# A change to a kernel

A Trainium2 kernel in raw Bass. Each change is traced through the code before it is run; then its result is given, and at the end why.

## The inputs

From the reference program:

~~~python
D_MODEL = 1024
BATCH = 1
SEQ = 1024
DEPTH = 1
DEC_BATCH = 8
DEC_SEQ = 8
PAST_LEN = 4096
PAGE_SIZE = 128
D_MIX = D_MODEL
D_ATTN = D_MIX // 2
D_CONV = D_MIX - D_ATTN
HEAD_DIM = 64
N_HEADS = D_ATTN // HEAD_DIM
N_IDX_HEADS = 8
IDX_DIM = 32
TOPK_MAX = 256
CONV_WIDTH = 3
D_FF = 4 * D_MODEL
N_BUCKETS = 32
MAX_DISTANCE = 128
Q_BLOCK = 128
EPS = 1e-6
ATTN_SCALE = HEAD_DIM ** -0.5
INDEX_SCALE = (IDX_DIM ** -0.5) * (N_IDX_HEADS ** -0.5)
SPLITS = (D_ATTN, D_ATTN, D_ATTN,
          N_IDX_HEADS * IDX_DIM, IDX_DIM,
          N_IDX_HEADS,
          D_CONV, D_CONV, D_CONV)
D_IN = sum(SPLITS)
kernel_name = "hymba_dsa_shortconv_decode_step"
_drawn_inputs = setup_inputs
def setup_inputs(seed: int = 0) -> dict:
    key = jax.random.key(seed)
    ks = jax.random.split(key, 20)
    n_pages = PAST_LEN // PAGE_SIZE
    in_use = DEC_BATCH * n_pages
    n_phys = in_use + max(1, in_use // 4)
    f32 = jnp.float32
    nrm = lambda k, shape, s=1.0: (jax.random.normal(k, shape, f32) * s)
    page_table = jax.random.permutation(ks[0], n_phys)[:in_use].reshape(DEC_BATCH, n_pages).astype(jnp.int32)
    return {
        "x_prompt": nrm(ks[1], (BATCH, SEQ, D_MODEL)),
        "x_sample": nrm(ks[2], (DEC_BATCH, DEC_SEQ, D_MODEL)),
        "cache_k": nrm(ks[3], (DEPTH, n_phys, PAGE_SIZE, N_HEADS, HEAD_DIM)),
        "cache_v": nrm(ks[4], (DEPTH, n_phys, PAGE_SIZE, N_HEADS, HEAD_DIM)),
        "cache_kidx": nrm(ks[5], (DEPTH, n_phys, PAGE_SIZE, IDX_DIM)),
        "state_conv": nrm(ks[6], (DEPTH, DEC_BATCH, CONV_WIDTH - 1, D_CONV)),
        "page_table": page_table,
        "rel_bias": nrm(ks[7], (N_BUCKETS, N_HEADS), 0.5),
        "g_mix": 1.0 + nrm(ks[8], (DEPTH, D_MODEL), 0.01),
        "w_in": nrm(ks[9], (DEPTH, D_MODEL, D_IN), D_MODEL ** -0.5),
        "conv_w": nrm(ks[10], (DEPTH, CONV_WIDTH, D_CONV), CONV_WIDTH ** -0.5),
        "w_out": nrm(ks[11], (DEPTH, D_MIX, D_MODEL), D_MIX ** -0.5),
        "g_mlp": 1.0 + nrm(ks[12], (DEPTH, D_MODEL), 0.01),
        "w_up": nrm(ks[13], (DEPTH, D_MODEL, D_FF), D_MODEL ** -0.5),
        "w_down": nrm(ks[14], (DEPTH, D_FF, D_MODEL), D_FF ** -0.5),
        "g_final": 1.0 + nrm(ks[15], (D_MODEL,), 0.01),
    }
def setup_inputs(seed=0):
    import zlib
    import numpy as np
    out = dict(_drawn_inputs(seed))
    spreads = {}
    factors = {}
    for name, (base, spread) in spreads.items():
        noise = np.random.default_rng([zlib.crc32(name.encode()), seed]).standard_normal(out[name].shape)
        drawn = base * np.exp(spread * noise) if base else spread * noise
        out[name] = __import__('jax').numpy.asarray(drawn.astype(out[name].dtype))
    for name, factor in factors.items():
        out[name] = (out[name] * factor).astype(out[name].dtype)
    return out
~~~

## The kernel

This version passes the check below. Parts that the changes do not touch are left out, as marked.

~~~python
from contextlib import ExitStack
import numpy as np
import concourse.bass as bass
from concourse import mybir
from concourse.alu_op_type import AluOpType as ALU
ACT = mybir.ActivationFunctionType
F32 = mybir.dt.float32
F32R = mybir.dt.float32r
I32 = mybir.dt.int32
BF16 = mybir.dt.bfloat16
U16 = mybir.dt.uint16
U8 = mybir.dt.uint8
AX = mybir.AxisListType.X
ds = bass.ds
P = 128
D = 1024
KT = D // P
SEQ = 1024
NB = SEQ // P
DB, DS = 8, 8
SMP = DB * DS
TOK = SEQ + SMP
PAST, PAGE = 4096, 128
NPG = PAST // PAGE
NPAIR = NPG // 2
H, HD = 8, 64
IH, ID = 8, 32
DA = H * HD
DC = D - DA
FF = 4 * D
TOPK = 256
NBUCK, MAXDIST = 32, 128
EPS = 1e-6
SCALE_Q = HD ** -0.5
SCALE_I = (ID ** -0.5) * (IH ** -0.5)
NEG = -1e30
LOW = -3.4028234663852886e38
TILES = [(t * P, min(P, TOK - t * P)) for t in range((TOK + P - 1) // P)]
NT = len(TILES)
CH = [(0, 384), (384, 384), (768, TOK - 768)]
CW = 384
C_Q, C_K, C_V, C_QI = 0, DA, 2 * DA, 3 * DA
C_KI = C_QI + IH * ID
C_BG = C_KI + ID + IH
C_CG, C_H = C_BG + DC, C_BG + 2 * DC
NIDX = ID + IH
DIN = C_H + DC
FIRST = TOPK // P
SEGW = [(i + 1) * P for i in range(FIRST, NB)]
NEWC = 2 * NPG * P // 4
SEGW.append(NEWC + SMP)
NSEG = len(SEGW)
SEGO = [sum(SEGW[:s]) for s in range(NSEG)]
SMPSEG = NSEG - 1
SCW = sum(SEGW)
TIEBITS = 13
R_GMIX, R_GMLP, R_GFIN, R_CW, R_ST = 0, KT, 2 * KT, 3 * KT, 3 * KT + 3 * (DC // P)
NROWS = R_ST + DB * 2 * (DC // P)
XW, LIMIT = KT * TOK, 52712
SBUF_BASE = 16512
K_ID, K_ONE, K_PAIR, K_M01, K_NF, K_CAUS, K_SQ = 0, 128, 256, 384, 448, 512, 768
KW = 776
# ... lines 63 to 81 left out
    def bucket(dist):
        n = np.maximum(dist, 0)
        half = NBUCK // 2
        nf = np.maximum(n, 1).astype(np.float32)
        large = half + (np.log(nf / np.float32(half)) / np.float32(math.log(MAXDIST / half))
                        * np.float32(NBUCK - half)).astype(np.int32)
        return np.where(n < half, n, np.minimum(large, NBUCK - 1))
# ... lines 89 to 114 left out
UNITS = []
# ... lines 116 to 132 left out
NFIRST = next(u for u, x in enumerate(UNITS) if x[0] == "v")
UPOS = {(k, x): u for u, (k, x, _) in enumerate(UNITS)}
UCNT = []
# ... lines 136 to 139 left out
NPB = 6
LAST_OF_SLAB = {2: ("k", NT - 1), 3: ("q", (3, 2)), 4: ("bg", (0, 2)), 5: ("bg", (1, 2))}
VLAG = 10
LGN = NB * H
NSTEP = LGN + VLAG + 1
NTILE = DB * NPAIR
STEP_MAX = {H * (b + 1): b for b in range(DB)}
STEP_SUM = {H * (b + 1) + 2: b for b in range(DB)}
STEP_OUT = {H * (b + 1) + VLAG: b for b in range(DB)}
QKN, _q = [], 0
for _s in range(NSTEP):
    _q += _s < LGN or _s in STEP_OUT
    QKN.append(_q)
STEP_ROW = {H * (i + 1) + 1: i for i in range(NB)}
STEP_TURN = {H * (i + 1) + 2: i for i in range(NB)}
def build(nc, a, outs):
    ctx = ExitStack()
    with ctx:
        def sem(name):
            return ctx.enter_context(nc.semaphore(name))
        def at(name, lo, n, dtype=F32):
            return nc.alloc_sbuf_tensor_at(name, [P, n], dtype, offset=SBUF_BASE + 4 * lo).ap()
# ... lines 162 to 164 left out
        def span(lo, hi):
            assert hi <= XW or XW <= lo
            return x_region[:, lo:hi] if hi <= XW else arena[:, lo - XW:hi - XW]
        psum = ctx.enter_context(nc.psum_tensor("psum", [P, 8, 512], F32))
        btab = nc.dram_tensor("bias_scratch", [H, P, 383], F32).ap()
        wscr = nc.dram_tensor("wi_scratch", [SMP, IH], F32).ap()
        top = [0]
        def place(n, at=None):
            if at is None:
                at = top[0]
                top[0] += n
            return span(at, at + n), at
        def v3(ap, **k):
            return ap.rearrange("p (a b) -> p a b", **k)
# ... lines 179 to 224 left out
        V_, VAT = place(NT * DA)
        V = v3(V_, a=NT)
        QIAT = top[0]
# ... lines 228 to 241 left out
        HR = (top[0] + 7) // 8 * 8 - 8 - 2 * CW
# ... lines 243 to 248 left out
        RQ_, _ = place(512, KTAT + 3072)
        RQ = RQ_.rearrange("p (q h r) -> p q h r", q=DS, h=H)
# ... lines 251 to 255 left out
        WB_, _ = place(1024, KTAT + 2048)
        WB = v3(WB_, a=DB)
        SEL_, _ = place(1024, KTAT + 3072)
        SEL = v3(SEL_, a=DB)
# ... lines 260 to 263 left out
        SC, SCAT = place(SCW, XAT)
# ... lines 265 to 268 left out
        RANK = span(QIAT, QIAT + 1056).bitcast(U16)
        TZ = span(QIAT + 1056, QIAT + 2112).bitcast(U16)
        cum = span(NTAT + 8192, NTAT + 8704).bitcast(U16)
        TM = span(QIAT, QIAT + 1056).bitcast(BF16)
        QB_, _ = place(2048, QIAT + 1056)
        QB = QB_.rearrange("p (b a c) -> p b a c", b=DB, a=4)
# ... lines 275 to 287 left out
        LW = NPAIR * P + SMP
        L_, LAT = place(2 * LW, XAT + SEGO[SMPSEG])
        L = v3(L_, a=2)
# ... lines 291 to 302 left out
        def split(name, n, hi_at, lo_at, a):
            hi = at(name + "_hi", hi_at, n, F32R)
            lo = at(name + "_lo", lo_at, n, F32R)
            full = at(name + "_full", lo_at, n)
            return v3(hi, a=a), v3(lo, a=a), v3(full, a=a)
        HW_ = 4 * CW
        hrelu = v3(at("hrelu", HR, 2 * CW), a=2)
        MB = (KTAT + 7) // 8 * 8
        n_hi, n_lo, n_full = split("n", KT * TOK, MIXAT, NTAT, KT)
        wd_hi, wd_lo, wd_full = split("wdn", 4096, MB, MB + 4096, 4)
        h_hi, h_lo, h_full = split("h", 2 * HW_, MB + 8192, MB + 8192 + 2 * HW_, 2 * 4)
        wu_hi, wu_lo, wu_full = split("wup", 4096, MB + 12288 + 4 * HW_, MB + 8192 + 4 * HW_, KT)
        assert MB + 16384 + 4 * HW_ <= HR
        yrow = [span(MIXAT + 1024 * s, MIXAT + 1024 * (s + 1)) for s in range(2)]
        def bank(b):
            return psum[:, b, :]
# ... lines 319 to 341 left out
        wout_in, x2_turned, x2_dve, x2_act = sem("wout_in"), sem("x2_turned"), sem("x2_dve"), sem("x2_act")
        wup_in, wdn_in, wo_ready, wo_done = sem("wup_in"), sem("wdn_in"), sem("wo_ready"), sem("wo_done")
        up_ready, h_ready, dn_ready, y_done = sem("up_ready"), sem("h_ready"), sem("dn_ready"), sem("y_done")
        wup_hi, wup_lo, wdn_hi, wdn_lo, h_act = sem("wup_hi"), sem("wup_lo"), sem("wdn_hi"), sem("wdn_lo"), sem("h_act")
        pool_turns = sem("pool_turns")
        y_turned, up_relu, yr_act, yr_dve = sem("y_turned"), sem("up_relu"), sem("yr_act"), sem("yr_dve")
        x_in = [sem(f"x_in{t}") for t in range(NT)]
# ... lines 349 to 363 left out
        def rows_of(big, smp, t):
            o, w = TILES[t]
            return big[o:o + w, :] if t < NB else smp
# ... lines 367 to 377 left out
        NIX = (NB - FIRST + 1) * IH
        ptc, tot = [], 0
        for n in range(LGN):
            ptc.append(tot)
            tot += 1 if n // H < 4 else 2
        pcount = [0]
        for n in range(LGN):
            pcount.append(pcount[-1] + (1 if n // H >= 4 else 0))
        def stat_bank(r, c):
            return c if r == 0 else 6 + c % 2
        GROUP = [(kind, c, j) for kind, c in (("up", 0), ("up", 1), ("down", 0), ("up", 2), ("down", 1), ("down", 2))
                 for j in range(4 if kind == "up" else KT)]
        GCNT = [sum(x[0] == kind for x in GROUP[:u]) for u, (kind, _, _) in enumerate(GROUP)]
        @block.sync
        def _(sp):
# ... lines 393 to 412 left out
            def load_slab(n):
                if n == 0:
                    sp.dma_start(slab[:, 0, :, 0:IH * ID + NIDX], w_in_v[:, :, C_QI:C_QI + IH * ID + NIDX]).then_inc(slab_in[0], 16)
                elif n < 4:
                    c0 = (C_V, C_K, C_Q)[n - 1]
                    sp.dma_start(slab[:, n % 2, :, :], w_in_v[:, :, c0:c0 + 512]).then_inc(slab_in[n], 16)
                else:
                    for g, c0 in enumerate((C_CG, C_H, C_BG)):
                        c0 += (n - 4) * P
                        sp.dma_start(slab[:, n % 2, :, g * P:(g + 1) * P], w_in_v[:, :, c0:c0 + P]).then_inc(slab_in[n], 16)
# ... lines 423 to 441 left out
            for n in range(4, 8):
                sp.wait_ge(pj_ready, UPOS[LAST_OF_SLAB[n - 2]] + 1)
                load_slab(n)
            sp.wait_ge(pj_ready, len(UNITS))
            sp.wait_ge(bt_out, 16)
            sp.dma_start(nbias, bass.AP(btab.tensor, P - 1, [[382, P], [383 * P, H], [1, 2 * P]])).then_inc(nbias_in, 16)
            sp.dma_start(own_head_u[0:SMP, :], a["c_bd"]).then_inc(seld_in, 16)
            sp.wait_ge(ust, 32)
            sp.dma_start(seld_u, a["c_seld"]).then_inc(seld_in, 16)
            sp.wait_ge(ptab_in, 48)
            def pages(i, src, ring, ring_in, used):
                _, ids = nc.values_load_multi_w_load_instructions(
                    ptb[0:1, ds(i * 8, 8)], engines=[mybir.EngineType.SP], min_val=0, max_val=src.shape[0] - 1,
                    skip_runtime_bounds_check_because="the page table holds indices of physical pages")
                for s in range(4):
                    sp.wait_ge(used, i * 4 + s + 1)
                    for g in range(2):
                        sp.dma_start(ring[64 * g:64 * g + 64, s, :, :],
                                     src[ds(ids[2 * s + g], 1), :, :].rearrange("o r (k d) -> (o r) k d", k=2)).then_inc(ring_in[s], 16)
            with sp.Fori(0, VLAG // 2) as i:
                pages(i, ck, kring, kring_in, k_used)
            with sp.Fori(VLAG // 2, LGN // 2) as i:
                pages(i, ck, kring, kring_in, k_used)
                pages(i - VLAG // 2, cv, vring, vring_in, v_used)
            with sp.Fori(LGN // 2, NSTEP // 2) as i:
                pages(i - VLAG // 2, cv, vring, vring_in, v_used)
            sp.wait_ge(pv_done, LGN)
            sp.wait_ge(kt_used, NTILE)
            for t in range(NT):
                sp.dma_start(xrow2[t][0:TILES[t][1], :], rows_of(xp, xs, t)).then_inc(x2_in[t], 16)
            sp.dma_start(wout, w_out_v).then_inc(wout_in, 16)
            sp.wait_ge(x2_turned, 2 * NT)
            sp.dma_start(wu_full, w_up_v[:, :, 0:512]).then_inc(wup_in, 16)
            sp.wait_ge(wo_ready, 3 * KT)
            sp.dma_start(wd_full, w_dn_v[:, 0:4, :]).then_inc(wdn_in, 16)
            with sp.Fori(1, 8) as g:
                sp.wait_ge(up_ready, g * 12)
                sp.dma_start(wu_full, w_up_v[:, :, ds(g * 512, 512)]).then_inc(wup_in, 16)
                sp.wait_ge(dn_ready, g * 24)
                sp.dma_start(wd_full, w_dn_v[:, ds(g * 4, 4), :]).then_inc(wdn_in, 16)
            for t in range(NT):
                sp.wait_ge(yr_act, t + 1)
                sp.wait_ge(yr_dve, t + 1)
                sp.dma_start(rows_of(yp, ys, t), yrow[t % 2][0:TILES[t][1], :]).then_inc(yst[t % 2], 16)
            sp.wait_ge(yst[0], 16 * 5)
            sp.wait_ge(yst[1], 16 * 4)
        @block.gpsimd
        def _(pool):
            def store_k(t):
                pool.wait_ge(pj_act, UCNT[UPOS[("k", t)]])
                pool.dma_start(rows_of(kp, ks, t), krow[0:TILES[t][1], t % 2, :]).then_inc(kst[t % 2], 16)
            pool.wait_ge(pgidx_in, 16)
            pool.wait_ge(x_turned, 2 * NT)
            pool.indirect_dma_start(kx, None, cki, bass.IndirectOffsetOnAxis(ap=pgidx[:, 0:1], axis=0)).then_inc(kx_in, 16)
            pool.wait_ge(pj_act, UCNT[UPOS[("idx", NT - 1)]])
            for t in range(NT):
                pool.dma_start(rows_of(kip, kis, t), kiw[0:TILES[t][1], t, 0:ID]).then_inc(kist, 16)
            for it in range(NB - FIRST):
                pool.wait_ge(ix_acc, IH * (it + 1))
                dg = seg[it][:, SEGW[it] - P:SEGW[it]]
                pool.affine_select(out=dg, in_=dg, compare_op=ALU.is_ge, fill=LOW, base=0,
                                   pattern=[[-1, P]], channel_multiplier=1).then_inc(causal_done, 1)
            pool.wait_ge(kx_turned, 8)
            pool.indirect_dma_start(kx, None, cki, bass.IndirectOffsetOnAxis(ap=pgidx[:, 1:2], axis=0)).then_inc(kx_in, 16)
            for t in range(NT):
                pool.wait_ge(pj_act, UCNT[UPOS[("v", t)]])
                pool.dma_start(rows_of(vp, vs, t), V[0:TILES[t][1], t, :]).then_inc(vst, 16)
            for t in range(NT):
                store_k(t)
            pool.wait_ge(urow_ready, 1)
            pool.dma_start(cp, urow_[0:2, :]).then_inc(ust, 16)
            pool.dma_start(cs, urow_[2:18, :]).then_inc(ust, 16)
            pool.wait_ge(nbias_in, 16)
            for i in range(NB):
                c0 = P if i == 0 else 0
                if i >= FIRST:
                    pool.wait_ge(sel_done, i - FIRST + 2)
                m = (const[:, K_CAUS + c0:K_CAUS + 2 * P] if i < FIRST
                     else seg[i - FIRST][:, (i - 1) * P:(i + 1) * P])
                for h in range(H):
                    if i:
                        pool.wait_ge(lg_max, H * (i - 1) + h + 1)
                    pool.tensor_tensor(mnear[:, h, c0:2 * P], nbias[:, h, c0:2 * P], m, ALU.add).then_inc(mnear_ready, 1)
            with pool.Fori(0, 8) as g:
                pool.wait_ge(wup_in, g * 16 + 16)
                pool.sem_inc(pool_turns, 1)
                pool.tensor_copy(wu_hi, wu_full).then_inc(wup_hi, 1)
                pool.wait_ge(wup_hi, g + 1)
                pool.sem_inc(pool_turns, 1)
                pool.tensor_tensor(wu_lo, wu_full, wu_hi, ALU.subtract).then_inc(wup_lo, 1)
                pool.wait_ge(wdn_in, g * 16 + 16)
                pool.sem_inc(pool_turns, 1)
                pool.tensor_copy(wd_hi, wd_full).then_inc(wdn_hi, 1)
                pool.wait_ge(wdn_hi, g + 1)
                pool.sem_inc(pool_turns, 1)
                pool.tensor_tensor(wd_lo, wd_full, wd_hi, ALU.subtract).then_inc(wdn_lo, 1)
            pool.wait_ge(kist, 16 * NT)
            pool.wait_ge(vst, 16 * NT)
            pool.wait_ge(kst[0], 16 * 5)
            pool.wait_ge(kst[1], 16 * 4)
            pool.wait_ge(ust, 32)
        @block.scalar
        def _(act):
            def rms(r, c):
                o, w = CH[c]
                for k in range(KT):
                    n = 24 * r + 8 * c + k
                    if n >= 2:
                        act.wait_ge(sq_used, n - 1)
                    act.activation(sq[:, n % 2, 0:w], xT[:, k, o:o + w], ACT.Square).then_inc(sq_ready, 1)
                act.wait_ge(sq_used, 24 * r + 8 * c + 8)
                if 3 * r + c >= 1:
                    act.wait_ge(norm_ready, 3 * r + c)
                act.activation(root[:, 0:w], psum[:, stat_bank(r, c), 0:w], ACT.Sqrt, bias=eps, scale=1.0 / D).then_inc(root_ready, 1)
            for t, (o, w) in enumerate(TILES):
                act.wait_ge(x_turned, 2 * t + 2)
                act.activation(xT[:, 4:8, o:o + w], bank((2 * t + 1) % 8).rearrange("p (a b) -> p a b", a=4)[:, :, 0:w],
                               ACT.Copy).then_inc(xt_act, 1)
            act.wait_ge(xt_dve, NT)
            act.wait_ge(xt_act, NT)
            act.wait_ge(eps_set, 1)
            for c in range(3):
                rms(0, c)
            def unit(u):
                kind, x, e = UNITS[u]
                if e != "act":
                    return
                act.wait_ge(pj_ready, u + 1)
                b = bank(u % NPB)
                if kind == "idx":
                    w = TILES[x][1]
                    ins = act.activation(kiw[0:w, x, :], b[0:w, 0:NIDX], ACT.Copy)
                elif kind == "qi":
                    j, c = x
                    ins = act.activation(qiT[:, j, CH[c][0]:CH[c][0] + CH[c][1]], b[:, 0:CH[c][1]], ACT.Copy)
                elif kind == "v":
                    if x == 0:
                        act.wait_ge(bt_out, 16)
                    ins = act.activation(V[0:TILES[x][1], x, :], b[0:TILES[x][1], :], ACT.Copy)
                elif kind == "k":
                    w = TILES[x][1]
                    if x == 0:
                        act.wait_ge(cols_ready, 1)
                        act.wait_ge(si_sum, 32)
                    if x >= 2:
                        act.wait_ge(pj_ready, UPOS[("kt", x - 2)] + 1)
                        act.wait_ge(kst[x % 2], 16 * (x // 2))
                    ins = act.activation(krow[0:w, x % 2, :], b[0:w, :], ACT.Copy)
                elif kind == "kt":
                    o, w = TILES[x]
                    ins = act.activation(kT[:, :, o:o + w], b.rearrange("p (a b) -> p a b", a=4)[:, :, 0:w], ACT.Copy)
                elif kind == "q":
                    j, c = x
                    ins = act.activation(mixT[:, j, CH[c][0]:CH[c][0] + CH[c][1]], b[:, 0:CH[c][1]], ACT.Copy, scale=SCALE_Q)
                else:
                    ch, c = x
                    o, w = CH[c]
                    if ch and c == 0:
                        act.wait_ge(conv_done, ch)
                    if c < 2:
                        ins = act.activation(ubuf[:, 2 + o:2 + o + w], b[:, 0:w], ACT.Copy)
                    else:
                        act.activation(ubuf[:, 2 + o:2 + SEQ], b[:, 0:SEQ - o], ACT.Copy).then_inc(act_step, 1)
                        ins = act.activation(usm[:, :, 2:10], b[:, SEQ - o:w].rearrange("p (b t) -> p b t", b=DB), ACT.Copy)
                ins.then_inc(pj_act, 1)
            for u in range(NFIRST):
                unit(u)
            for n in range(NIX):
                it = n // IH
                r, w = (P, SEGW[it]) if it < NB - FIRST else (SMP, SMP)
                act.wait_ge(ix_ready, n + 1)
                v = psum[0:r, 2 * (n % 3):2 * (n % 3) + 2, :].rearrange("p a b -> p (a b)")[:, 0:w]
                act.activation(v, v, ACT.Relu).then_inc(ix_relu, 1)
            for half in range(2):
                for g in range(0, 8, 2):
                    if half:
                        act.wait_ge(si_ready, 16)
                    act.wait_ge(kx_turned, 8 * half + g + 1)
                    act.activation(kiTc[:, 4 * g:4 * g + 4, :], bank(6).rearrange("p (a b) -> p a b", a=4), ACT.Copy).then_inc(kc_act, 1)
                for n in range(16 * half, 16 * half + 16):
                    act.wait_ge(si_ready, n + 1)
                    if n >= 2:
                        act.wait_ge(si_sum, n - 1)
                    act.activation(relu[:, n % 2, :], bank(4 + n % 2), ACT.Relu).then_inc(si_relu, 1)
            for u in range(NFIRST, len(UNITS)):
                unit(u)
            act.wait_ge(act_step, 4)
            def kt_evac(m):
                act.wait_ge(kt_ready, m + 1)
                if m >= 2:
                    act.wait_ge(kt_used, m - 1)
                act.activation(KTb[:, (2 * m) % 4, :, :], bank(4).rearrange("p (a b) -> p a b", a=4), ACT.Copy).then_inc(kt_act, 1)
            for n in range(NSTEP):
                if VLAG <= n < LGN + VLAG:
                    act.wait_ge(pd_ready, n - VLAG + 1)
                    if n >= VLAG + 2:
                        act.wait_ge(v_used, 4 + 2 * (n - VLAG - 1))
                    i = act.activation(PTd[:, n % 2, 0:256], bank(2)[:, 0:256], ACT.Copy)
                    if (n - VLAG) % H == 0:
                        i = act.activation(PTd[0:SMP, n % 2, 256:384], bank(2)[0:SMP, 256:384], ACT.Copy)
                    i.then_inc(pd_done, 1)
                if n < LGN:
                    kt_evac(2 * n)
                    i, h = divmod(n, H)
                    w = (i + 1) * P
                    act.wait_ge(lg_max, n + 1)
                    act.activation(prob[:, n % 2, 0:w], prob[:, n % 2, 0:w], ACT.Exp, bias=nmx[:, n % 4:n % 4 + 1],
                                   accum_out=rs8[:, i % 2, h:h + 1]).then_inc(p_ready, 1)
                    kt_evac(2 * n + 1)
                if n in STEP_MAX:
                    b = STEP_MAX[n]
                    act.wait_ge(mx_ready, b + 1)
                    act.activation(L[:, b % 2, :], L[:, b % 2, :], ACT.Exp, bias=dneg[:, b % 2:b % 2 + 1],
                                   accum_out=dsum[:, b % 2:b % 2 + 1]).then_inc(exp_done, 1)
                if 1 <= n <= LGN:
                    m = n - 1
                    act.wait_ge(pt_ready, ptc[m] + 1)
                    if m >= 2:
                        act.wait_ge(pv_done, m - 1)
                    k = min(4, m // H + 1)
                    act.activation(probT[:, m % 2, 0:k, :], bank(2).rearrange("p (a b) -> p a b", a=4)[:, 0:k, :], ACT.Copy).then_inc(pt_act, 1)
            act.wait_ge(l_done, QKN[-1])
            for t, (o, w) in enumerate(TILES):
                act.wait_ge(x2_turned, 2 * t + 2)
                act.activation(xT[:, 4:8, o:o + w], bank((2 * t + 1) % 8).rearrange("p (a b) -> p a b", a=4)[:, :, 0:w],
                               ACT.Copy).then_inc(x2_act, 1)
            for c in range(3):
                act.wait_ge(wo_done, KT * (c + 1))
                rms(1, c)
            def mlp(g):
                for u, (kind, c, f) in enumerate(GROUP):
                    if kind == "down":
                        continue
                    o, w = CH[c]
                    i = GCNT[u]
                    act.wait_ge(up_ready, g * 12 + i + 1)
                    if not (isinstance(g, int) and g == 0 and i < 2):
                        act.wait_ge(h_act, g * 12 + i - 1)
                    act.activation(hrelu[:, i % 2, 0:w], bank(u % 6)[:, 0:w], ACT.Relu).then_inc(up_relu, 1)
                    if f == 0 and c == 0 and not isinstance(g, int) or f == 0 and c == 0 and g:
                        act.wait_ge(dn_ready, g * 24)
                    if f == 0 and c == 2:
                        act.wait_ge(dn_ready, g * 24 + KT)
                    act.wait_ge(up_relu, g * 12 + i + 1)
                    act.activation(h_full[:, 4 * (c % 2) + f, 0:w], hrelu[:, i % 2, 0:w], ACT.Square)
                    act.activation(h_hi[:, 4 * (c % 2) + f, 0:w], hrelu[:, i % 2, 0:w], ACT.Square).then_inc(h_act, 1)
            mlp(0)
            with act.Fori(1, 7) as g:
                mlp(g)
            mlp(7)
            act.wait_ge(h_act, 96)
            for c in range(3):
                act.wait_ge(y_done, 7 * 24 + KT * (c + 1))
                rms(2, c)
            for t, (o, w) in enumerate(TILES):
                act.wait_ge(y_turned, 2 * t + 2)
                if t >= 2:
                    act.wait_ge(yst[t % 2], 16 * (t // 2))
                act.activation(yrow[t % 2][0:w, 512:1024], bank((2 * t + 1) % 8)[0:w, :], ACT.Copy).then_inc(yr_act, 1)
        @block.tensor
        def _(pe):
            def rms(r, c):
                o, w = CH[c]
                if r and c == 2:
                    pe.wait_ge(root_ready, 3 * r + 1)
                for k in range(KT):
                    n = 24 * r + 8 * c + k
                    pe.wait_ge(sq_ready, n + 1)
                    pe.matmul(psum[:, stat_bank(r, c), 0:w], ones, sq[:, n % 2, 0:w], start=(k == 0), stop=(k == KT - 1)).then_inc(sq_used, 1)
            pe.sem_inc(k_used, 4)
            pe.sem_inc(v_used, 4)
            pe.wait_ge(const_in, 16)
            for t, (o, w) in enumerate(TILES):
                pe.wait_ge(x_in[t], 16)
                for g in range(2):
                    if t >= 4:
                        pe.wait_ge((xt_dve, xt_act)[g], t - 3)
                    for k in range(4):
                        i = pe.transpose(bank((2 * t + g) % 8)[:, k * P:k * P + w], xrow[t][0:w, (4 * g + k) * P:(4 * g + k + 1) * P],
                                         ident[0:w, 0:w])
                    i.then_inc(x_turned, 1)
            pe.wait_ge(rows_in, 80)
            pe.wait_ge(xt_dve, NT)
            pe.wait_ge(xt_act, NT)
            pe.transpose(bank(7)[:, 0:NROWS], prow, ident[0:NROWS, 0:NROWS]).then_inc(rows_turned, 1)
            pe.wait_ge(rbd_ready, 1)
            pe.wait_ge(ohp_in, 16)
            pe.matmul(bank(5)[0:H, 0:383], rbd[0:NBUCK, :], ohp[0:NBUCK, :], start=True, stop=True).then_inc(bt_ready, 1)
            pe.wait_ge(ohs_in, 16)
            pe.wait_ge(rq_ready, 1)
            for t in range(3):
                out = bank(6)[64 * t:64 * t + 64, 0:P] if t < 2 else bank(6)[0:64, P:P + SMP]
                for q in range(DS):
                    o = (t * DS + q) * P
                    i = pe.matmul(out, RQ_[0:NBUCK, q * 64:(q + 1) * 64], ohs[0:NBUCK, o:o + out.shape[1]],
                                  start=(q == 0), stop=(q == DS - 1), skip_group_check=True)
            i.then_inc(bs_ready, 1)
            for c in range(3):
                rms(0, c)
            def unit(u):
                kind, x, e = UNITS[u]
                b = bank(u % NPB)
                if u >= NPB and not NFIRST <= u < NFIRST + NPB:
                    pe.wait_ge(pj_act if UNITS[u - NPB][2] == "act" else pj_dve, UCNT[u - NPB])
                if u == 0:
                    pe.wait_ge(norm_ready, 3)
                    pe.wait_ge(bt_sb, 1)
                if kind == "idx":
                    if x == 0:
                        pe.wait_ge(slab_in[0], 16)
                    o, w = TILES[x]
                    for k in range(KT):
                        i = pe.matmul(b[0:w, 0:NIDX], nT[:, k, o:o + w], slab[:, 0, k, IH * ID:IH * ID + NIDX], start=(k == 0), stop=(k == KT - 1))
                elif kind == "kit":
                    o, w = TILES[x]
                    pe.wait_ge(kirep_ready, x + 1)
                    i = pe.transpose(b[:, 0:w], kirep[0:w, x % 2, :], ident[0:w, 0:w])
                elif kind in ("v", "k"):
                    s = int(kind == "v")
                    if x == 0:
                        pe.wait_ge(slab_in[2 - s], 16)
                    o, w = TILES[x]
                    for k in range(KT):
                        i = pe.matmul(b[0:w, :], nT[:, k, o:o + w], slab[:, s, k, :], start=(k == 0), stop=(k == KT - 1))
                elif kind == "kt":
                    o, w = TILES[x]
                    pe.wait_ge(pj_act, UCNT[UPOS[("k", x)]])
                    for k in range(4):
                        i = pe.transpose(b[:, k * P:k * P + w], krow[0:w, x % 2, k * P:(k + 1) * P], ident[0:w, 0:w])
                else:
                    j, c = x
# ... lines 773 to 820 left out
                def sums(n):
                    pe.wait_ge(si_relu, n + 1)
                    pe.matmul(bank(n % 4), WB[:, n // 4, :], relu[:, n % 2, :], start=(n < 4), stop=(n >= 28),
                              skip_group_check=True).then_inc(si_sum, 1)
# ... lines 825 to 846 left out
            bank6, bank2 = [None], [None]
            def k_turn(m):
                s = m % 4
                pe.wait_ge(kring_in[s], 32 * (m // 4 + 1))
                for kk in range(2):
                    if m:
                        pe.wait_ge((kt_act, kt_dve)[kk], m)
                    for k in range(4):
                        i = pe.transpose(bank(4 + kk)[:, k * P:(k + 1) * P], kring[:, s, kk, k * P:(k + 1) * P], ident)
                    i.then_inc((kt_ready, k_used)[kk], 1)
            def k_logits(n, tt):
                m = 2 * n + tt
                b, c = m // NPAIR, tt * P
                bias = m % NPAIR == NPAIR - 1
                pe.matmul(bank(6)[:, c:c + P], seld[:, b, :], TM[:, (m % NPAIR) * P:(m % NPAIR + 1) * P], start=True, stop=False,
                          skip_group_check=True)
                if bias:
                    pe.matmul(bank(6)[:, c:c + P], ident, bS_[:, 0:P], start=False, stop=False, skip_group_check=True)
                for kk in range(2):
                    pe.wait_ge((kt_act, kt_dve)[kk], m + 1)
                    for k in range(4):
                        i = pe.matmul(bank(6)[64 * kk:64 * kk + 64, c:c + P], QB[:, b, k, :], KTb[:, (2 * m + kk) % 4, k, :],
                                      start=False, stop=(k == 3), skip_group_check=True)
                i.then_inc(kt_used, 1)
            def new_logits(b):
                o = bank(6)[:, 256:256 + SMP]
                pe.matmul(o, seld[:, b, :], TM[:, NEWC:NEWC + SMP], start=True, stop=False, skip_group_check=True)
                pe.matmul(o[0:64, :], ident[0:64, 0:64], bS_[0:64, P:P + SMP], start=False, stop=False, skip_group_check=True)
                for k in range(4):
                    pe.matmul(o[0:64, :], QB[:, b, k, :], kT[:, k, SEQ:TOK], start=False, stop=(k == 3), skip_group_check=True)
            def fold(b):
                pe.wait_ge(od_ready, b + 1)
                for k in range(4):
                    i = pe.matmul(bank(6)[:, 320 + 8 * k:328 + 8 * k], od[0:SMP, k * P:(k + 1) * P], const[0:SMP, K_SQ:K_SQ + DS],
                                  start=True, stop=True)
                return i
            def p_turn(n):
                j = n - VLAG
                b, t = j // H, 2 * (j % H)
                pe.wait_ge(exp_done, b + 1)
                if bank2[0]:
                    pe.wait_ge(*bank2[0])
                for k in range(2):
                    i = pe.transpose(bank(2)[:, k * P:(k + 1) * P], L[:, b % 2, (t + k) * P:(t + k + 1) * P], ident)
                if t == 0:
                    i = pe.transpose(bank(2)[0:SMP, 256:384], L[:, b % 2, NPAIR * P:LW], ident)
                i.then_inc(pd_ready, 1)
                bank2[0] = (pd_done, j + 1)
            def vals(n, tt):
                j = n - VLAG
                m = 2 * j + tt
                b, s = m // NPAIR, m % 4
                pe.wait_ge(pd_done, j + 1)
                if m % NPAIR == 0:
                    if b:
                        pe.wait_ge(od_ready, b)
                    pe.matmul(bank(7)[0:64, :], PTd[0:SMP, n % 2, 256:320], V[0:SMP, NT - 1, :], start=True, stop=False)
                pe.wait_ge(vring_in[s], 32 * (m // 4 + 1))
                for kk in range(2):
                    i = pe.matmul(bank(7)[0:64, :], PTd[:, n % 2, tt * P + kk * 64:tt * P + kk * 64 + 64], vring[:, s, kk, :],
                                  start=False, stop=(m % NPAIR == NPAIR - 1 and kk == 1))
                i.then_inc(v_used, 1)
            def logits(n):
                i_, h = divmod(n, H)
                w = (i_ + 1) * P
                if n:
                    pe.wait_ge(lg_max, n)
                r0 = 64 * (h % 2)
                for c in range(0, w, 512):
                    cw = min(512, w - c)
                    i = pe.matmul(psum[:, c // 512, 0:cw], mixT[r0:r0 + 64, h // 2, i_ * P:(i_ + 1) * P],
                                  kT[r0:r0 + 64, h // 2, c:c + cw], start=True, stop=True)
                i.then_inc(lg_ready, 1)
            def turn(n, g):
                i_ = n // H
                if 4 * g > i_:
                    return
                pe.wait_ge(p_ready, n + 1)
                if bank2[0]:
                    pe.wait_ge(*bank2[0])
                for k in range(4 * g, min(4 * g + 4, i_ + 1)):
                    i = pe.transpose(bank(2)[:, (k - 4 * g) * P:(k - 4 * g + 1) * P], prob[:, n % 2, k * P:(k + 1) * P], ident)
                i.then_inc(pt_ready, 1)
                bank2[0] = (pt_dve, pcount[n + 1]) if g else (pt_act, n + 1)
            def values(n):
                i_, h = divmod(n, H)
                pe.wait_ge(pt_act, n + 1)
                if i_ >= 4:
                    pe.wait_ge(pt_dve, pcount[n + 1])
                if h == 0 and i_:
                    pe.wait_ge(arow_ready, i_)
                for k in range(i_ + 1):
                    i = pe.matmul(bank(3)[:, h * HD:(h + 1) * HD], probT[:, n % 2, k, :], V[:, k, h * HD:(h + 1) * HD],
                                  start=(k == 0), stop=(k == i_))
                i.then_inc(pv_done, 1)
            for n in range(NSTEP):
                if VLAG <= n < LGN + VLAG:
                    p_turn(n)
                if n < LGN:
                    k_turn(2 * n)
                if 2 <= n < LGN + 2:
                    values(n - 2)
                if n < LGN:
                    if n % H == 0:
                        pe.wait_ge(mnear_ready, 1)
                    logits(n)
                if VLAG <= n < LGN + VLAG:
                    vals(n, 0)
                if n < LGN or n in STEP_OUT:
                    if bank6[0]:
                        pe.wait_ge(*bank6[0])
                    if n in STEP_OUT:
                        fold(STEP_OUT[n]).then_inc(folded, 1)
                if n < LGN:
                    if n % H == 0:
                        new_logits(n // H)
                    k_logits(n, 0)
                    k_turn(2 * n + 1)
                if 1 <= n <= LGN:
                    turn(n - 1, 0)
                if VLAG <= n < LGN + VLAG:
                    vals(n, 1)
                if n < LGN:
                    k_logits(n, 1)
                bank6[0] = (l_done, QKN[n])
                if 1 <= n <= LGN:
                    turn(n - 1, 1)
                if n in STEP_TURN:
                    i_ = STEP_TURN[n]
                    pe.wait_ge(arow_ready, i_ + 1)
                    pe.wait_ge(*bank2[0])
                    for k in range(4):
                        i = pe.transpose(bank(2)[:, k * P:(k + 1) * P], arow[:, k * P:(k + 1) * P], ident)
                    i.then_inc(arow_turned, 1)
                    bank2[0] = (blk_done, i_ + 1)
            pe.wait_ge(*bank2[0])
            pe.wait_ge(*bank6[0])
            for t, (o, w) in enumerate(TILES):
                pe.wait_ge(x2_in[t], 16)
                for g in range(2):
                    if t >= 4:
                        pe.wait_ge((x2_dve, x2_act)[g], t - 3)
                    for k in range(4):
                        i = pe.transpose(bank((2 * t + g) % 8)[:, k * P:k * P + w], xrow2[t][0:w, (4 * g + k) * P:(4 * g + k + 1) * P],
                                         ident[0:w, 0:w])
                    i.then_inc(x2_turned, 1)
            pe.wait_ge(x2_dve, NT)
            pe.wait_ge(x2_act, NT)
            pe.wait_ge(wout_in, 16)
            for u in range(3 * KT):
                c, j = divmod(u, KT)
                o, w = CH[c]
                if u == 2 * KT:
                    rms(1, 0)
                if u >= 6:
                    pe.wait_ge(wo_done, u - 5)
                for k in range(KT):
                    i = pe.matmul(bank(u % 6)[:, 0:w], wout[:, k, j * P:(j + 1) * P], mixT[:, k, o:o + w], start=(k == 0), stop=(k == KT - 1))
                i.then_inc(wo_ready, 1)
            rms(1, 1)
            def mlp(g):
                first = isinstance(g, int) and g == 0
                last = isinstance(g, int) and g == 7
                pe.wait_ge(wup_lo, g + 1)
                for u, (kind, c, j) in enumerate(GROUP):
                    o, w = CH[c]
                    b = bank(u % 6)[:, 0:w]
                    if j == 0 and kind == "up" and first:
                        pe.wait_ge(norm_ready, 4 + c)
                    if u < 6:
                        if first:
                            pe.wait_ge(wo_done, 3 * KT - 5 + u)
                        else:
                            pe.wait_ge(y_done, g * 24 - 5 + u)
                    elif GROUP[u - 6][0] == "up":
                        pe.wait_ge(up_relu, g * 12 + GCNT[u - 6] + 1)
                    else:
                        pe.wait_ge(y_done, g * 24 + GCNT[u - 6] + 1)
                    if kind == "up":
                        col = slice(j * P, (j + 1) * P)
                        for k in range(KT):
                            pe.matmul(b, wu_hi[:, k, col], n_hi[:, k, o:o + w], start=(k == 0), stop=False)
                            pe.matmul(b, wu_hi[:, k, col], n_lo[:, k, o:o + w], start=False, stop=False)
                            i = pe.matmul(b, wu_lo[:, k, col], n_hi[:, k, o:o + w], start=False, stop=(k == KT - 1))
                        i.then_inc(up_ready, 1)
                    else:
                        if j == 0:
                            if c == 0:
                                pe.wait_ge(wdn_lo, g + 1)
                            pe.wait_ge(h_ready, g * 12 + 4 * (c + 1))
                        col = slice(j * P, (j + 1) * P)
                        for f in range(4):
                            hf = 4 * (c % 2) + f
                            pe.matmul(b, wd_hi[:, f, col], h_hi[:, hf, 0:w], start=(f == 0), stop=False)
                            pe.matmul(b, wd_hi[:, f, col], h_lo[:, hf, 0:w], start=False, stop=False)
                            i = pe.matmul(b, wd_lo[:, f, col], h_hi[:, hf, 0:w], start=False, stop=(f == 3))
                        i.then_inc(dn_ready, 1)
                    if first and u == 3:
                        rms(1, 2)
                    if last and (kind, c, j) == ("down", 1, KT - 1):
                        rms(2, 0)
                if last:
                    rms(2, 1)
                    rms(2, 2)
# ... lines 1051 to 1068 left out
        def _(dve):
            steps = [0, 0]
            def link(ins):
                ins.then_inc(dve_step, 1)
                steps[1] += 1
                dve.wait_ge(dve_step, steps[0] + steps[1])
            def rms(r, c):
                o, w = CH[c]
                dve.wait_ge(root_ready, 3 * r + c + 1)
                link(dve.reciprocal(root[:, 0:w], root[:, 0:w]))
                for k in range(KT):
                    i = dve.scalar_tensor_tensor(out=(n_full if r == 1 else nT)[:, k, o:o + w], in0=xT[:, k, o:o + w], scalar=colsT[:, r * KT + k:r * KT + k + 1],
                                                 in1=root[:, 0:w], op0=ALU.mult, op1=ALU.mult)
                if r == 1:
                    link(i)
                    link(dve.tensor_copy(n_hi[:, :, o:o + w], n_full[:, :, o:o + w]))
                    i = dve.tensor_tensor(n_lo[:, :, o:o + w], n_full[:, :, o:o + w], n_hi[:, :, o:o + w], ALU.subtract)
                i.then_inc(norm_ready, 1)
# ... lines 1087 to 1109 left out
            def kirep_make(t):
                w = TILES[t][1]
                dve.wait_ge(pj_act, UCNT[UPOS[("idx", t)]])
                if t >= 2:
                    dve.wait_ge(pj_ready, UPOS[("kit", t - 2)] + 1)
                dve.tensor_copy(kirep[0:w, t % 2, :].rearrange("p (a b) -> p a b", a=4),
                                kiw[0:w, t:t + 1, 0:ID].broadcast_to([w, 4, ID])).then_inc(kirep_ready, 1)
# ... lines 1117 to 1156 left out
            def conv_in(ch):
                for c in range(3):
                    unit(UPOS[("h", (ch, c))])
            def conv_out(ch):
                for c in range(3):
                    unit(UPOS[("bg", (ch, c))])
# ... lines 1163 to 1218 left out
            def both_halves():
                dve.tensor_copy(cnt2[0:64, 0:1], cnt[64:128, SMPSEG:NSEG])
                link(dve.tensor_copy(cnt2[64:128, 0:1], cnt[0:64, SMPSEG:NSEG]))
                link(dve.tensor_tensor(dc, dc, cnt2[:, 0:1], ALU.add))
            def count(op, cmp_):
                for s in [SMPSEG] + list(range(SMPSEG)):
                    i = dve.tensor_scalar(junk[:, SEGO[s]:SEGO[s] + SEGW[s]], seg[s], cmp_[:, s:s + 1], None, op, op1=ALU.add, accum_out=cnt[:, s:s + 1])
                link(i)
                both_halves()
            count(ALU.is_ge, cand)
            link(dve.tensor_scalar(thri, cnt, float(TOPK), -1.0, ALU.is_ge, ALU.add))
            def loop(lo, hi, per, body):
                base = steps[1]
                with dve.Fori(lo, hi) as it:
                    steps[0], steps[1] = (it - lo) * per, base
                    body(it)
                    assert steps[1] == base + per, (steps, base)
                steps[0], steps[1] = 0, base + (hi - lo) * per
            def bit(it):
                link(dve.tensor_tensor(candi, thri, ints[:, ds(it, 1)].broadcast_to([P, NSEG]), ALU.bitwise_xor))
                count(ALU.is_ge, cand)
                link(dve.tensor_scalar(gei, cnt, float(TOPK), -1.0, ALU.is_ge, ALU.mult))
                link(dve.tensor_tensor(gei, gei, ints[:, ds(it, 1)].broadcast_to([P, NSEG]), ALU.bitwise_and))
                link(dve.tensor_tensor(thri, thri, gei, ALU.bitwise_xor))
# ... lines 1243 to 1260 left out
            def tie_bit(it):
                link(dve.tensor_tensor(tc, tv, tieb[:, ds(it, 1)], ALU.add))
                link(dve.tensor_scalar(junk[:, 0:SEGW[SMPSEG]], TZ, tc, None, ALU.is_ge, op1=ALU.add, accum_out=dc))
                both_halves()
                link(dve.tensor_tensor(gm, dc, need[:, SMPSEG:NSEG], ALU.is_ge))
                link(dve.tensor_tensor(gm, gm, tieb[:, ds(it, 1)], ALU.mult))
                link(dve.tensor_tensor(tv, tv, gm, ALU.add))
# ... lines 1268 to 1292 left out
            def prompt_mask(s):
                w = SEGW[s]
                th = thr[:, s:s + 1]
                e, cu = eqb[:, 0:w], cum[:, 0:w]
                link(dve.tensor_scalar(e, seg[s], th, None, ALU.is_equal))
                link(dve.tensor_tensor_scan(cu, ones[:, 0:1].broadcast_to([P, w]), e, 0.0, ALU.mult, ALU.add))
                link(dve.scalar_tensor_tensor(out=e, in0=cu, scalar=need[:, s:s + 1], in1=e, op0=ALU.is_gt, op1=ALU.mult))
                link(dve.scalar_tensor_tensor(out=seg[s], in0=seg[s], scalar=th, in1=e, op0=ALU.is_lt, op1=ALU.add))
                dve.tensor_scalar(seg[s], seg[s], NEG, None, ALU.mult).then_inc(sel_done, 1)
# ... lines 1302 to 1328 left out
            def turn(n):
                i_, h = divmod(n, H)
                if i_ < 4:
                    return
                dve.wait_ge(pt_ready, ptc[n] + 2)
                dve.wait_ge(pv_done, n - 1)
                dve.tensor_copy(probT[:, n % 2, 4:i_ + 1, :], bank(2).rearrange("p (a b) -> p a b", a=4)[:, 0:i_ - 3, :]).then_inc(pt_dve, 1)
            def block_row(i_):
                dve.wait_ge(p_ready, H * (i_ + 1))
                link(dve.reciprocal(rinv8, rs8[:, i_ % 2, :]))
                dve.wait_ge(pv_done, H * (i_ + 1))
                if i_:
                    dve.wait_ge(arow_turned, i_)
                dve.tensor_tensor(arow.rearrange("p (h d) -> p h d", h=H), bank(3).rearrange("p (h d) -> p h d", h=H),
                                  rinv8.rearrange("p (h o) -> p h o", o=1).broadcast_to([P, H, HD]), ALU.mult).then_inc(arow_ready, 1)
            def block_cols(i_):
                dve.wait_ge(arow_turned, i_ + 1)
                dve.tensor_copy(mixT[:, 0:4, i_ * P:(i_ + 1) * P], bank(2).rearrange("p (a b) -> p a b", a=4)).then_inc(blk_done, 1)
            def kt_evac(m):
                dve.wait_ge(k_used, m + 5)
                if m >= 2:
                    dve.wait_ge(kt_used, m - 1)
                dve.tensor_copy(KTb[:, (2 * m + 1) % 4, :, :], bank(5).rearrange("p (a b) -> p a b", a=4)).then_inc(kt_dve, 1)
            def swap_halves(src):
                dve.tensor_copy(dsw[0:64, :], src[64:128, :])
                link(dve.tensor_copy(dsw[64:128, :], src[0:64, :]))
            def l_evac(n):
                if n in STEP_OUT:
                    dve.wait_ge(folded, STEP_OUT[n] + 1)
                if n < LGN:
                    dve.wait_ge(kt_used, 2 * n + 2)
                    b, j = divmod(n, H)
# ... lines 1361 to 1372 left out
            for n in range(NSTEP):
# ... lines 1374 to 1385 left out
                if n in STEP_SUM:
# ... lines 1387 to 1391 left out
                    link(dve.reciprocal(drs[:, b % 2:b % 2 + 1], dsw))
                if n < LGN:
                    kt_evac(2 * n)
                    logit_max(n)
                    kt_evac(2 * n + 1)
                if n < LGN or n in STEP_OUT:
                    l_evac(n)
                if n < SMPSEG:
                    prompt_mask(n)
                if 1 <= n <= LGN:
                    turn(n - 1)
                if n in STEP_ROW:
# ... lines 1404 to 1418 left out
            def mlp(g):
                for u, (kind, c, j) in enumerate(GROUP):
                    o, w = CH[c]
                    i = GCNT[u]
                    if kind == "up":
                        hf = 4 * (c % 2) + j
                        dve.wait_ge(h_act, g * 12 + i + 1)
                        dve.tensor_tensor(h_lo[:, hf, 0:w], h_full[:, hf, 0:w], h_hi[:, hf, 0:w], ALU.subtract).then_inc(h_ready, 1)
                    else:
                        dve.wait_ge(dn_ready, g * 24 + i + 1)
                        if not isinstance(g, int) or g:
                            dve.wait_ge(y_done, g * 24 + i - 23)
                        dve.tensor_tensor(xT[:, j, o:o + w], bank(u % 6)[:, 0:w], xT[:, j, o:o + w], ALU.add).then_inc(y_done, 1)
                    if isinstance(g, int) and g == 7 and (kind, c, j) == ("down", 2, 1):
                        rms(2, 0)
            dve.wait_ge(wo_done, 3 * KT)
# ... lines 1435 to 1445 left out
NAMES = ["x_prompt", "x_sample", "cache_k", "cache_v", "cache_kidx", "state_conv", "page_table", "rel_bias",
         "g_mix", "w_in", "conv_w", "w_out", "g_mlp", "w_up", "w_down", "g_final"]
OUTS = [(1, SEQ, D), (DB, DS, D), (1, 1, SEQ, H, HD), (1, 1, SEQ, H, HD), (1, 1, SEQ, ID), (1, 1, 2, DC),
        (1, DB, DS, H, HD), (1, DB, DS, H, HD), (1, DB, DS, ID), (1, DB, 2, DC)]
def kernel(**inputs):
# ... lines 1451 to 1456 left out
    for n, v in given.items():
        arrays[f"in_{n}"] = v
        aps[n] = nc.dram_tensor(f"in_{n}", v.shape, mybir.dt.from_np(v.dtype), kind="ExternalInput").ap()
    outs = [nc.dram_tensor(f"out_{i}", s, F32, kind="ExternalOutput").ap() for i, s in enumerate(OUTS)]
# ... lines 1461 to 1464 left out
~~~

## The check

Each version is built for the chip and then run in the instruction-level simulator with its race detector on. The run must end, and the outputs must be finite and agree with the reference within bounds. A version can fail by a data race, a semaphore race, a deadlock, NaN or inf, wrong values, a read of memory that it has not written, or a refusal by the build. The simulator fills memory that was never written with NaN and refuses most reads of bytes that still belong to an earlier tile.

## Change 1, to the kernel above

~~~diff
--- before.py
+++ after.py
@@ -523,9 +523,6 @@
                         pool.wait_ge(lg_max, H * (i - 1) + h + 1)
                     pool.tensor_tensor(mnear[:, h, c0:2 * P], nbias[:, h, c0:2 * P], m, ALU.add).then_inc(mnear_ready, 1)
             with pool.Fori(0, 8) as g:
-                pool.wait_ge(wup_in, g * 16 + 16)
-                pool.sem_inc(pool_turns, 1)
-                pool.tensor_copy(wu_hi, wu_full).then_inc(wup_hi, 1)
                 pool.wait_ge(wup_hi, g + 1)
                 pool.sem_inc(pool_turns, 1)
                 pool.tensor_tensor(wu_lo, wu_full, wu_hi, ALU.subtract).then_inc(wup_lo, 1)
@@ -632,6 +629,8 @@
                     act.wait_ge(kt_used, m - 1)
                 act.activation(KTb[:, (2 * m) % 4, :, :], bank(4).rearrange("p (a b) -> p a b", a=4), ACT.Copy).then_inc(kt_act, 1)
             for n in range(NSTEP):
+                if n < LGN:
+                    kt_evac(2 * n)
                 if VLAG <= n < LGN + VLAG:
                     act.wait_ge(pd_ready, n - VLAG + 1)
                     if n >= VLAG + 2:
@@ -641,7 +640,6 @@
                         i = act.activation(PTd[0:SMP, n % 2, 256:384], bank(2)[0:SMP, 256:384], ACT.Copy)
                     i.then_inc(pd_done, 1)
                 if n < LGN:
-                    kt_evac(2 * n)
                     i, h = divmod(n, H)
                     w = (i + 1) * P
                     act.wait_ge(lg_max, n + 1)
@@ -665,6 +663,10 @@
                 act.wait_ge(x2_turned, 2 * t + 2)
                 act.activation(xT[:, 4:8, o:o + w], bank((2 * t + 1) % 8).rearrange("p (a b) -> p a b", a=4)[:, :, 0:w],
                                ACT.Copy).then_inc(x2_act, 1)
+            def up_weights(g):
+                act.wait_ge(wup_in, g * 16 + 16)
+                act.activation(wu_hi, wu_full, ACT.Copy).then_inc(wup_hi, 1)
+            up_weights(0)
             for c in range(3):
                 act.wait_ge(wo_done, KT * (c + 1))
                 rms(1, c)
@@ -685,6 +687,8 @@
                     act.wait_ge(up_relu, g * 12 + i + 1)
                     act.activation(h_full[:, 4 * (c % 2) + f, 0:w], hrelu[:, i % 2, 0:w], ACT.Square)
                     act.activation(h_hi[:, 4 * (c % 2) + f, 0:w], hrelu[:, i % 2, 0:w], ACT.Square).then_inc(h_act, 1)
+                if not isinstance(g, int) or g < 7:
+                    up_weights(g + 1)
             mlp(0)
             with act.Fori(1, 7) as g:
                 mlp(g)
@@ -940,10 +944,10 @@
                                   start=(k == 0), stop=(k == i_))
                 i.then_inc(pv_done, 1)
             for n in range(NSTEP):
+                if n < LGN:
+                    k_turn(2 * n)
                 if VLAG <= n < LGN + VLAG:
                     p_turn(n)
-                if n < LGN:
-                    k_turn(2 * n)
                 if 2 <= n < LGN + 2:
                     values(n - 2)
                 if n < LGN:
~~~

### Trace

1. The hunks in order.
 - Pool `Fori(0, 8)`: loses `wait_ge(wup_in, ...)`, one `sem_inc(pool_turns, 1)` and the copy into `wu_hi`. It touches `wu_full`, `wu_hi`, `wup_in`, `wup_hi`.
 - Scalar main loop, two hunks: `kt_evac(2 * n)` now precedes the `PTd` copy. Banks 4 and 2; `kt_ready`, `kt_used`, `pd_ready`, `v_used`.
 - Scalar: new `up_weights`, called with 0 before `rms(1, c)`.
 - Scalar `mlp`: `up_weights(g + 1)` at the end when g < 7.
 - Tensor main loop: `k_turn(2 * n)` now precedes `p_turn(n)`. Banks 4, 5 and 2.

2. Pool lost its wait on the weight DMA. Can it read `wu_full` too early? Its first line is now `pool.wait_ge(wup_hi, g + 1)`. That count is raised by `act.activation(wu_hi, wu_full, ACT.Copy).then_inc(wup_hi, 1)`, which follows `act.wait_ge(wup_in, g * 16 + 16)`. So DMA, then copy, then subtract: both bytes read are ordered through one semaphore. `wu_lo` shares the bytes of `wu_full` (offset `MB + 8192 + 4 * HW_`), so the subtract overwrites what ScalarE reads; `wup_hi` is raised on the copy's completion, which covers that too.

3. Trip counts of `up_weights`: argument 0 before `rms(1, ...)`; `mlp(0)` gives 1; `Fori(1, 7)` gives 2 to 7; `mlp(7)` gives none. That is 8 increments of `wup_hi`, against Pool waits for 1 to 8. `wup_in` thresholds are 16, 32, ..., 128; SP issues one load plus seven, 128 in all.

4. Could a later load fill an earlier `wup_in` wait, or be overwritten early? SP issues load g after `up_ready >= g * 12`. Those matmuls follow `wup_lo >= g`, which follows `wup_hi >= g`, which follows ScalarE passing the previous wait. One load is in flight at a time. The new `wu_hi` write for g = 1 follows `wup_in >= 32`, hence `up_ready >= 12`, hence every read of the old `wu_hi`, matmuls completing in program order as the Trainium skill's TensorE page states.

5. Does `up_weights(g + 1)` close a cycle? Take g = 3: ScalarE waits for `wup_in >= 80`. SP needs `dn_ready >= 72` (downs of g = 2), then `up_ready >= 48`, all twelve up units of g = 3. ScalarE's last `h_act` of g = 3 already followed the twelfth. The `hrelu` releases those units needed are behind it as well. The down units need `h_ready` from DVE and `wdn_lo >= 4` from Pool; Pool's trip 3 used `wup_hi >= 4`, given at the end of `mlp(2)`. No edge returns to the wait. For g = 0, the load needs `x2_turned >= 18`, and ScalarE has finished all its `x2_act` copies before it waits.

6. Is `wu_hi` free when ScalarE writes it first? The span is MB+18432 to MB+22528, under the asserted `HR`. The gate is the same DMA count, behind all `x2_turned`, and ScalarE has also passed `l_done` and every `lg_max`. Pool's earlier `mnear` work is behind `lg_max`, so moving the writer off Pool loses no order visible here.

7. Legality: `wu_hi` is F32R in SBUF, as is `h_hi`, which ScalarE writes through `ACT.Square`. Both operands are [128, 8, 512]. The skill's ScalarE page gives fp32 internal compute, so the copy rounds once into F32R and the remainder is taken from the same stored value.

8. `pool_turns` now ends at 24, not 32. No printed line waits on it; the left-out lines are not judged.

9. Main loop, n = 10: PE `k_turn(20)` waits `kt_act >= 20` and `kt_dve >= 20`, raised by trip 9's `kt_evac(19)` on both engines. It writes banks 4 and 5 and raises `kt_ready` to 21. ScalarE's moved `kt_evac(20)` needs that and `kt_used >= 19`, from `k_logits` of trip 9. Next `p_turn(10)` needs `exp_done >= 1` (ScalarE trip 8) and bank 2 free (ScalarE trip 9). Then the `PTd` copy gets `pd_ready >= 1`. Both queues changed order alike, so neither waits on the other's later item.

10. n = 40 and n = 73. At 40, DVE's `kt_evac(79)` of trip 39 needs `kt_used >= 78`, from `k_logits(39, 0)` or before: tile 77 is in trip 38. At 73, `n < LGN` is false and only `p_turn` and the `PTd` copy remain, as ordered before.

11. Page rings: tile 4i of `kring` needs `k_used >= 4i + 1`, raised by an earlier trip's `k_turn`; `v_used` comes from `vals`, unmoved. An earlier `k_turn` can only release SP sooner. In ScalarE, `i` is rebound by `divmod` after the `PTd` block, so no stale name is used.

12. Weighing: no fault was found in the printed lines. The riskiest new access is ScalarE's read of `wu_full` before Pool overwrites it as `wu_lo`; `pool.wait_ge(wup_hi, g + 1)` closes it. The forecast is that the version passes, with the unprinted parts as remaining doubt.

Verdict before the run: it passes the check (chance of passing: 92 in 100).

### Result

The version passed the check.

## Why change 1 passed

A near version deadlocked:

~~~text
DeadlockException: Deadlock detected!
simulate(): machine quiescent with 22 timeline(s) still parked — deadlock:
  core 0 I-13673: parked on SemWait { wait: SyncWait { sync_type: semaphore, id: 115, ant_name: Some("root_ready"), wait_mode: sem_ge_imm, wait_value: Some(6), wait_reg: None }, receive_overhead_ns: 7 }
  core 0 I-14196: parked on SemWait { wait: SyncWait { sync_type: semaphore, id: 192, ant_name: Some("up_ready"), wait_mode: sem_ge_reg, wait_value: None, wait_reg: Some("SP_tmp_507") }, receive_overhead_ns: 0 }
[cut]
~~~

From that version to this one:

~~~diff
--- before.py
+++ after.py
@@ -664,11 +664,11 @@
                 act.activation(xT[:, 4:8, o:o + w], bank((2 * t + 1) % 8).rearrange("p (a b) -> p a b", a=4)[:, :, 0:w],
                                ACT.Copy).then_inc(x2_act, 1)
-            for c in range(3):
-                act.wait_ge(wo_done, KT * (c + 1))
-                rms(1, c)
             def up_weights(g):
                 act.wait_ge(wup_in, g * 16 + 16)
                 act.activation(wu_hi, wu_full, ACT.Copy).then_inc(wup_hi, 1)
             up_weights(0)
+            for c in range(3):
+                act.wait_ge(wo_done, KT * (c + 1))
+                rms(1, c)
             def mlp(g):
                 for u, (kind, c, f) in enumerate(GROUP):
~~~

The place most easily broken is where the first copy into `wu_hi` stands in ScalarE's queue. The tensor engine's third norm step, `rms(1, 2)`, runs inside its `mlp(0)` at `if first and u == 3`, behind `pe.wait_ge(wup_lo, g + 1)`. Pool raises `wup_lo` only after `pool.wait_ge(wup_hi, g + 1)`, and ScalarE now raises `wup_hi`.

In the near version `up_weights(0)` followed the loop over `rms(1, c)`. ScalarE's `rms(1, 2)` needs `sq_used` from the tensor engine, which waited for `wup_lo`, which waited for the copy still queued behind that step on ScalarE. The message fits: `root_ready` at 6 is `3 * r + c + 1` with r = 1, c = 2, likely the vector engine's wait. The `up_ready` wait on an SP register is likely `sp.wait_ge(up_ready, g * 12)` at g = 1, since no up unit had run.

Here `up_weights(0)` precedes that loop. Its only wait is `wup_in >= 16`, whose load needs `x2_turned >= 18`; ScalarE has already issued its nine `x2_act` copies, so the wait is met. Before the change Pool made this copy in its own queue, not behind ScalarE's norm steps.

The rule, from the code: an engine takes its own waits in order, so a copy that releases another engine must stand ahead of every wait that needs that release.

On a chip. No chip run of this version is shown, and a pass in the simulator leaves that open.

The trace in hindsight. The forecast was right. Step 5 decided it, with "ScalarE has finished all its x2_act copies before it waits"; that shows the first copy can run. It did not name the tensor engine's `rms(1, 2)` behind `wup_lo`, the reason the copy must precede ScalarE's `rms(1, 2)`, so the real risk was closed only in part. Step 11 says `k_used` is "raised by an earlier trip's `k_turn`"; for i = 0 the counts 1 to 4 come from `pe.sem_inc(k_used, 4)`. Its "`v_used` comes from `vals`" misses `pe.sem_inc(v_used, 4)` in the same way. Step 6 leans on the left-out `logit_max` for the finish of the last `mnear` work, and step 8 on left-out lines for `pool_turns`; the pass settles both for the simulator.

To carry over. When a copy moves from one engine's queue to another's, check every wait that precedes it in the new queue: in the near version the norm step `rms(1, 2)` ahead of it needed the tensor engine, which itself waited on that copy.
